# A change to a kernel

A Trainium2 kernel in raw Bass. Each change is traced through the code before it is run; then its result is given, and at the end why.

## The inputs

From the reference program:

~~~python
D_MODEL = 1024
BATCH = 1
SEQ = 512
DEPTH = 1
CHUNK = 64
Q_BLOCK = 128
POOL_WIDTH = D_MODEL // 2
POOL_WINDOWS = (2, 4, 8, 16)
N_POOL_GROUPS = len(POOL_WINDOWS)
POOL_GROUP = POOL_WIDTH // N_POOL_GROUPS
SB_HEAD_DIM = 64
SB_HEADS = (D_MODEL // 2) // SB_HEAD_DIM
SB_WIDTH = SB_HEADS * SB_HEAD_DIM
IN_WIDTH = POOL_WIDTH + 3 * SB_WIDTH
N_BRANCHES = 2
D_FF = 4 * D_MODEL
RMS_EPS = 1e-6
DEPTH_2 = 2
N_META = 16
N_A_LAYERS = DEPTH_2 // 2
N_B_LAYERS = DEPTH_2 - N_A_LAYERS
NORM_EPS = 1e-6
GDN_QK_HEADS = 8
GDN_V_HEADS = 16
GDN_DK = 128
GDN_DV = 128
GDN_CONV = 4
GDN_CHUNK = 64
GDN_QK_W = GDN_QK_HEADS * GDN_DK
GDN_V_W = GDN_V_HEADS * GDN_DV
GDN_CONV_W = 2 * GDN_QK_W + GDN_V_W
GDN_IN_W = GDN_CONV_W + GDN_V_W + 2 * GDN_V_HEADS
MLA_HEADS = 16
MLA_NOPE = 128
MLA_ROPE = 64
MLA_V = 128
MLA_Q_RANK = 256
MLA_KV_RANK = 128
MLA_QK = MLA_NOPE + MLA_ROPE
MLA_V_W = MLA_HEADS * MLA_V
MLA_IN_W = MLA_Q_RANK + MLA_V_W
ROPE_THETA = 10000.0
def setup_inputs(seed=0):
    out = dict(first_inputs(seed))
    for name, value in second_inputs(seed + 1).items():
        if name != "x":
            out[name + "_2"] = value
    return out
def setup_inputs(seed=0):
    import zlib
    import numpy as np
    out = dict(_drawn_inputs(seed))
    spreads = {}
    factors = {'pool_scale': 3.732,
     'b_gate': 8.0,
     'g_post_mix': 3.021,
     'g_pre_mlp': 3.278,
     'g_post_mlp': 3.426,
     'pre_norm_2': 2.696,
     'post_norm_2': 3.822,
     'gdn_out_norm_2': 5.064,
     'kv_norm_2': 5.725,
     'kv_latent_norm_2': 5.904,
     'mla_q_latent_norm_2': 8.0}
    for name, (base, spread) in spreads.items():
        noise = np.random.default_rng([zlib.crc32(name.encode()), seed]).standard_normal(out[name].shape)
        drawn = base * np.exp(spread * noise) if base else spread * noise
        out[name] = __import__('jax').numpy.asarray(drawn.astype(out[name].dtype))
    for name, factor in factors.items():
        out[name] = (out[name] * factor).astype(out[name].dtype)
    return out
~~~

## The kernel

This version passes the check below. Parts that the changes do not touch are left out, as marked.

~~~python
import concourse.bass as bass
import numpy as np
from concourse import mybir
from contextlib import ExitStack
F32 = mybir.dt.float32
FR = mybir.dt.float32r
BF16 = mybir.dt.bfloat16
ALU = mybir.AluOpType
ACT = mybir.ActivationFunctionType
AX = mybir.AxisListType
P = 128
D = 1024
KT = D // P
SEQ, META = 512, 16
T = META + SEQ
HALF = T // 2
PW = KT * P
RING = 4
AHEAD = 2
NG = 4
# ... lines 21 to 29 left out
P_BR = P_GATE + 8
P_OUT = P_BR + 8
P_FF = P_OUT + 8
P_GDN = P_FF + 64
P_KV = P_GDN + 64
# ... lines 35 to 41 stand in the diff
WIDTHS = (8, 4, 16, 8, 8, 8, 8, 8, 8, 8, 8, 1, 2, 1, 1, 16)
COL = {n: sum(WIDTHS[:i]) for i, n in enumerate(NAMES)}
NCOL = sum(WIDTHS)
(IDENT, TRI_U, NEG_TRI, NEG_ONES, ONES, MASK_SB, MASK_MLA, MEAN_D, MEAN_128, MEAN_256,
 NEG_TRIL_16, NEG_TRIU_16, META_LEVELS, LANE_LEVELS) = range(14)
# ... lines 47 to 76 left out
def build(nc, A, out):
    ctx = ExitStack()
    with ctx:
# ... lines 80 to 85 left out
        X = sb("x_res", KT * T)[:].rearrange("p (k t) -> p k t", k=KT)
# ... lines 87 to 121 left out
        F = sb("work", 9408)
        with nc.sbuf_tensor("y_split", [P, 2 * KT * T], FR) as yt:
            Y = yt[:].rearrange("p (h k t) -> p h k t", h=2, k=KT)
        OV = sb("ov", 2 * KT * T)
# ... lines 126 to 131 left out
        PS = ctx.enter_context(nc.psum_tensor("ps", [P, 8, 512], F32))
# ... lines 133 to 139 left out
        N2r = norm_scratch(OV, 0, SEQ)
# ... lines 141 to 172 left out
        accT = F[:, 0:KT * T].rearrange("p (k t) -> p k t", k=KT)
# ... lines 174 to 185 left out
        S = quad(OV, 7680)
# ... lines 187 to 211 left out
        qlat = tuple(v[:, 0:SEQ] for v in NK["tmp"])
        qsq = tuple(v[:, 0:SEQ] for v in NK["sq"])
        qrs = NK["sum"][:, 0:SEQ]
        ckv = AUX[:, 0:2 * T].rearrange("p (h t) -> p h t", h=2)
        cq = AUX[:, 2 * T:2 * T + 4 * SEQ].rearrange("p (h k t) -> p h k t", h=2, k=2)
# ... lines 217 to 222 left out
              OV[:, 912:1552].rearrange("p (c n) -> p c n", c=CHUNKS))
        rq = (OV[:, 528:1040], OV[:, 1040:1552])
        VT = OV[:, 1552:4112].rearrange("p (c n) -> p c n", c=CHUNKS)
        YM = yt[:, 4112:8208].rearrange("p (h k t) -> p h k t", h=2, k=4)
# ... lines 227 to 233 stand in the diff
                sems[name] = ctx.enter_context(nc.semaphore(name))
            return sems[name]
        landed = [sem(f"landed{i}") for i in range(RING)]
        hi_ready = sem("hi_ready")
        lo_ready = sem("lo_ready")
        used = sem("panel_used")
        def mat(i, n=P):
            return mats[0:n, i, 0:n]
        def col(name, i=0, n=P):
            return cols[0:n, COL[name] + i:COL[name] + i + 1]
        def turn(p, i, length):
            return p if i is None else p + i * length
        def split_high(act, p, i=None, length=0):
            s = p % RING
            rounds = 16 * (p // RING + 1)
            act.wait_ge(landed[s], rounds if i is None else rounds + i * (16 * length // RING))
            if p >= RING:
                act.wait_ge(used, turn(p - RING + 1, i, length))
            act.activation(wsp[:, s, 0, :], raw[:, s, :], ACT.Copy).then_inc(hi_ready, 1)
        def split_low(pool, p, i=None, length=0):
            s = p % RING
            pool.wait_ge(hi_ready, turn(p + 1, i, length))
            pool.tensor_tensor(wsp[:, s, 1, :], raw[:, s, :], wsp[:, s, 0, :].bitcast(F32),
                               ALU.subtract).then_inc(lo_ready, 1)
        def mm3(pe, o, wh, wl, xh, xl, start, stop):
            pe.matmul(o, wh, xh, start=start, stop=False)
            pe.matmul(o, wh, xl, start=False, stop=False)
            return pe.matmul(o, wl, xh, start=False, stop=stop)
# ... lines 262 to 266 left out
        def panel(p, kt):
            s = p % RING
            c = slice(kt * P, (kt + 1) * P)
            return wsp[:, s, 0, c], wsp[:, s, 1, c]
        def tile_512(pe, p, b, x, i=None, length=0, x_ready=None, signal=True):
            pe.wait_ge(lo_ready, turn(p + 1, i, length))
# ... lines 273 to 277 left out
            last.then_inc(used, 1)
        def tile_T(pe, p, b, x, i=None, length=0, x_ready=None):
            pe.wait_ge(lo_ready, turn(p + 1, i, length))
# ... lines 281 to 284 left out
            last.then_inc(used, 1)
        NORMS = ["n1", "nA", "n2", "nB", "n3", "nC", "n4", "nD"]
        SPLITS = ["n1", "n2", "n3", "n4", "n5"]
        SCALED = ["n1", "n3"]
        ADDS = ["nA", "nB", "nC", "nD"]
        ON_PE = ["n2", "n3", "n4"]
        ON_DVE = ["n1", "nA", "nB", "nC", "nD"]
        def nth(tag, k, per=KT, among=NORMS):
            return per * among.index(tag) + k
        def split_ready(tag, k):
            return sem("norm_lo"), nth(tag, k, among=SPLITS)
        POOL_ADDS = (3, 5, 7)
        DVE_ADDS = (0, 1, 2, 4, 6)
        def added(tag, k):
            if k in POOL_ADDS:
                return sem("norm_added_pool"), nth(tag, POOL_ADDS.index(k) + 1, len(POOL_ADDS), among=ADDS)
            return sem("norm_added"), nth(tag, DVE_ADDS.index(k) + 1, len(DVE_ADDS), among=ADDS)
        def squares_read(tag, k):
            if tag in ON_PE:
                return sem("norm_acc"), nth(tag, k + 1, among=ON_PE)
            return sem("norm_sum"), nth(tag, max(1, k), KT - 2, among=ON_DVE)
        def norm_square(act, tag, src, N, kt, ready=None):
            if ready is not None:
                act.wait_ge(*ready(kt))
            if kt >= 2:
                act.wait_ge(*squares_read(tag, kt - 2))
            act.activation(N["sq"][kt % 2], src(kt), ACT.Square).then_inc(sem("norm_sq"), 1)
        def norm_squares(act, tag, src, N, ready=None):
            for kt in range(KT):
                norm_square(act, tag, src, N, kt, ready)
        def norm_sum_step(dve, tag, N, kt):
            dve.wait_ge(sem("norm_sq"), nth(tag, kt + 1))
            if kt > 1:
                dve.wait_ge(*squares_read(tag, kt - 1))
            dve.tensor_tensor(N["sum"], N["sq"][0] if kt == 1 else N["sum"], N["sq"][kt % 2],
                              ALU.add).then_inc(sem("norm_sum"), 1)
        def norm_sum(dve, tag, N):
            for kt in range(1, KT - 1):
                norm_sum_step(dve, tag, N, kt)
        def norm_mean(pe, tag, N, wide, b=4, m=MEAN_D):
            if tag in ON_PE:
                for kt in range(KT):
                    pe.wait_ge(sem("norm_sq"), nth(tag, kt + 1))
                    for a in range(2 if wide else 1):
                        w = HALF if wide else SEQ
                        last = pe.matmul(PS[:, b + a, 0:w], mat(m), N["sq"][kt % 2][:, a * w:(a + 1) * w],
                                         start=kt == 0, stop=kt == KT - 1)
                    last.then_inc(sem("norm_acc"), 1)
                return
            pe.wait_ge(*squares_read(tag, KT - 2))
            parts = ((b, slice(0, HALF)), (b + 1, slice(HALF, T))) if wide else ((b, slice(0, SEQ)),)
            for bank_, r in parts:
                pe.matmul(PS[:, bank_, 0:r.stop - r.start], mat(m), N["sum"][:, r], start=True, stop=False,
                          skip_group_check=True)
            pe.wait_ge(sem("norm_sq"), nth(tag, KT))
            for bank_, r in parts:
                last = pe.matmul(PS[:, bank_, 0:r.stop - r.start], mat(m), N["sq"][(KT - 1) % 2][:, r],
                                 start=False, stop=True, skip_group_check=True)
            last.then_inc(sem("norm_mean"), 1)
        def norm_rsqrt(act, tag, N, wide, b=4, to=None):
            if tag in ON_PE:
                act.wait_ge(*squares_read(tag, KT - 1))
            else:
                act.wait_ge(sem("norm_mean"), nth(tag, 1, 1, among=ON_DVE))
            src = acc2(b) if wide else PS[:, b, :]
            dst = two(N["rs"]) if wide else N["rs"]
            act.activation(dst, src, ACT.Ln, bias=col("eps")).then_inc(sem("norm_ln"), 1)
            act.wait_ge(sem("norm_ln"), nth(tag, 1, 1))
            act.activation(N["rs"] if to is None else to, N["rs"], ACT.Exp, scale=-0.5).then_inc(sem("norm_rs"), 1)
        def norm_apply(dve, tag, src, gain, N, lo_at, need=None):
            dve.wait_ge(sem("norm_rs"), nth(need or tag, 1, 1))
            for kt in range(KT + 1):
# ... lines 357 to 359 left out
                    dve.scalar_tensor_tensor(out=N["tmp"][kt % 2], in0=src(kt), scalar=col(gain, kt),
                                             in1=N["rs"], op0=ALU.mult, op1=ALU.mult)\
                       .then_inc(sem("norm_scaled"), 1)
                if kt:
                    dve.wait_ge(sem("norm_hi"), nth(tag, kt, among=SPLITS))
                    dve.tensor_tensor(lo_at(1, kt - 1), N["tmp"][(kt - 1) % 2],
                                      lo_at(0, kt - 1).bitcast(F32), ALU.subtract)\
                       .then_inc(sem("norm_lo"), 1)
        def norm_high(act, tag, N, at):
            for kt in range(KT):
                act.wait_ge(sem("norm_scaled"), nth(tag, kt + 1, among=SCALED))
                act.activation(at(0, kt), N["tmp"][kt % 2], ACT.Copy).then_inc(sem("norm_hi"), 1)
        def norm_add(dve, tag, src, gain, N, c, rs):
            dve.wait_ge(sem("norm_rs"), nth(tag, 1, 1))
            for kt in range(KT):
                if kt >= 2:
                    dve.wait_ge(*added(tag, kt - 2))
                dve.scalar_tensor_tensor(out=N["tmp"][kt % 2], in0=src(kt), scalar=col(gain, kt),
                                         in1=rs, op0=ALU.mult, op1=ALU.mult)\
                   .then_inc(sem("norm_branch"), 1)
                if kt in DVE_ADDS:
                    dve.wait_ge(sem("norm_branch"), nth(tag, kt + 1, among=ADDS))
                    dve.tensor_tensor(X[:, kt, c], X[:, kt, c], N["tmp"][kt % 2], ALU.add)\
                       .then_inc(sem("norm_added"), 1)
            dve.wait_ge(*added(tag, KT - 1))
        def gained_high(act, tag, kt, dst, src, gain, ready=None):
            if ready is not None:
                act.wait_ge(*ready)
            act.activation(dst, src, ACT.Copy, scale=col(gain, kt)).then_inc(sem("norm_hi"), 1)
        def gained_low(dve, tag, kt, dst, src, gain, hi):
            dve.wait_ge(sem("norm_hi"), nth(tag, kt + 1, among=SPLITS))
            dve.scalar_tensor_tensor(out=dst, in0=src, scalar=col(gain, kt), in1=hi.bitcast(F32),
                                     op0=ALU.mult, op1=ALU.subtract).then_inc(sem("norm_lo"), 1)
        def norm_add_odd(pool, tag, N, c):
            for kt in POOL_ADDS:
                pool.wait_ge(sem("norm_branch"), nth(tag, kt + 1, among=ADDS))
                pool.tensor_tensor(X[:, kt, c], X[:, kt, c], N["tmp"][1], ALU.add)\
                    .then_inc(sem("norm_added_pool"), 1)
        REAL, ALL = slice(META, T), slice(0, T)
# ... lines 399 to 423 left out
        def sigmoid(act, count, buf, out_ap):
            act.wait_ge(sem("sig_min"), count)
            act.activation(buf, buf, ACT.Ln, bias=1.0).then_inc(sem("sig_ln"), 1)
            act.wait_ge(sem("sig_ln"), count)
            act.activation(out_ap, buf, ACT.Exp, scale=-1.0).then_inc(sem("sigmoid"), 1)
        def carry_wait(pe, n):
            if n < P:
                pe.ldweights(mats_b[:, 0, :], tile_position=(0, 0))
        def joined(ap, l, odd):
            if len(ap.shape) == 2:
                return ap.rearrange("p (q two b) -> p q two b", two=2, b=2 ** l)[:, :, odd, :]
# ... lines 435 to 440 stand in the diff
            for q in range(4):
                sp.dma_start(X[:, 2 * q:2 * q + 2, META:T], A["x"][:, 2 * q:2 * q + 2, :]).then_inc(sem(f"x_in{q}"), 16)
            sp.dma_start(cols[:, :], A["cols"]).then_inc(sem("consts_in"), 16)
            sp.dma_start(mats[:, 0:NEG_TRIL_16, :], A["mats"][:, 0:NEG_TRIL_16, :]).then_inc(sem("consts_in"), 16)
            for p in range(RING):
                sp.dma_start(raw[:, p, :], A["w"][p]).then_inc(landed[p], 16)
            sp.dma_start(wp_raw, A["w_pool"]).then_inc(sem("small_in"), 16)
            sp.dma_start(wba_raw, A["w_ba"]).then_inc(sem("small_in"), 16)
            sp.dma_start(X[:, :, 0:META], A["meta"]).then_inc(sem("late_in"), 16)
            sp.dma_start(conv_w[:, :], A["conv"]).then_inc(sem("late_in"), 16)
            sp.dma_start(rows_ab[:, :], A["rows"]).then_inc(sem("late_in"), 16)
            sp.dma_start(mats[:, NEG_TRIL_16:NMAT, :], A["mats"][:, NEG_TRIL_16:NMAT, :])\
              .then_inc(sem("late_in"), 16)
            def refill(p, i=None, length=0):
                sp.wait_ge(lo_ready, turn(p + 1, i, length))
                src = A["w"][p + RING] if i is None else \
                    A["w"][bass.ds(i * length + (p + RING), 1)].rearrange("a p n -> p (a n)")
                sp.dma_start(raw[:, p % RING, :], src).then_inc(landed[p % RING], 16)
# ... lines 459 to 461 left out
            def gdn_group(g, first):
                def weights(j):
                    refill(turn(*gdn_panel(j, g)))
                def m_out(c):
                    sp.wait_ge(sem("g_m1"), gst(g, CHUNKS, ORDER.index(c) + 1))
                    if not first:
                        sp.wait_ge(sem("lanes_moved"), gst(g, ROWS_IN, 0))
# ... lines 469 to 477 left out
                if first:
                    sp.wait_ge(sem("ba_dve"), 7)
                    sp.dma_start(g_home.rearrange("a p t -> p a t"), decay_split.bitcast(F32))\
                      .then_inc(sem("rows_moved"), 16)
                    sp.wait_ge(sem("rows_moved"), 16)
# ... lines 483 to 490 left out
                sp.wait_ge(sem("lanes_moved"), gst(g, ROWS_IN, M_OUT))
                if not first:
                    sp.wait_ge(sem("g_t16"), gst(g, LATER, 0))
# ... lines 494 to 496 left out
                if g < NG - 1:
                    sp.wait_ge(sem("g_gr2"), gst(g, LATER, 0))
                    decays_in(g + 1)
                sp.wait_ge(sem("g_lane"), gst(g, LANE_OPS, LANE_OPS))
                sp.dma_start(w_home[0], lane_w).then_inc(sem("lanes_moved"), 16)
                sp.dma_start(w_home[1], lane_wt).then_inc(sem("lanes_moved"), 16)
                sp.wait_ge(sem("lanes_moved"), gst(g, ROWS_IN, W_OUT))
                for a, dst in enumerate((row_w, row_wt)):
                    sp.dma_start(dst.rearrange("p (a j) -> p a j", j=BLK),
# ... lines 506 to 508 left out
                    weights(j)
            gdn_groups(gdn_group)
            rest = STREAM - RING - (P_KV - RING)
            with sp.Fori(0, rest // RING) as i:
                for s in range(RING):
# ... lines 514 to 523 stand in the diff
                split_low(pool, p)
            with pool.Fori(0, (P_FF - P_PAIR) // RING) as i:
                for j in range(RING):
                    split_low(pool, P_PAIR + AHEAD + j, i, RING)
            norm_add_odd(pool, "nA", N1, REAL)
            pool.memset(F[:, 0:KT * SEQ], 0.0).then_inc(sem("acc_zero"), 1)
            with pool.Fori(0, (P_GDN - P_FF) // RING) as i:
                for j in range(RING):
                    split_low(pool, P_FF + AHEAD + j, i, RING)
            norm_add_odd(pool, "nB", N1, REAL)
            pool.memset(F[:, 0:KT * T], 0.0).then_inc(sem("acc_zero"), 1)
            def gdn_group(g, first):
                def low(j):
                    p, i, length = gdn_panel(j, g)
                    split_low(pool, p + AHEAD, i, length)
                w, wt = lane(lane_w), lane(lane_wt)
                def eliminate(k):
                    n = BLK - 1 - k
                    tmp = lane_tmp[:, 0:n * k].rearrange("p (i j) -> p i j", j=k)
# ... lines 543 to 548 left out
                    pool.tensor_tensor(below, below, tmp, ALU.subtract).then_inc(sem("g_lane"), 1)
# ... lines 550 to 580 left out
                if not first:
                    pool.wait_ge(sem("z_lo"), gst(g, 4, 0))
# ... lines 583 to 589 left out
                pool.tensor_tensor(TN[0][0:META, :, 0:META],
                                   mats[0:META, IDENT:IDENT + 1, 0:META].to_broadcast([META, HG, META]),
                                   C0[0][0:META, :, 0:META], ALU.subtract).then_inc(sem("g_t0"), 1)
# ... lines 593 to 601 left out
            for t in range(5):
                split_low(pool, P_KV - 4 + AHEAD + t)
            norm_add_odd(pool, "nC", NK, ALL)
            pool.memset(F[:, 0:KT * T], 0.0).then_inc(sem("acc_zero"), 1)
            for p in range(P_KV + AHEAD + 1, P_MLA + AHEAD):
                split_low(pool, p)
            def mla_group(g, first):
                for j in range(MLA_FIRST if first else 12):
# ... lines 610 to 618 stand in the diff
            norm_squares(act, "n1", lambda k: X[:, k, REAL], N1, ready=lambda k: (sem(f"x_in{k // 2}"), 16))
            act.wait_ge(sem("consts_in"), 32)
            act.activation(ones_r[:, 0, :], mats[:, NEG_TRI, :], ACT.Copy).then_inc(sem("const_act"), 1)
            act.activation(ones_r[:, 1, :], mats[:, NEG_ONES, :], ACT.Copy).then_inc(sem("const_act"), 1)
# ... lines 623 to 625 left out
            for p in range(AHEAD):
                split_high(act, p)
            norm_rsqrt(act, "n1", N1, False)
            norm_high(act, "n1", N1, hs(REAL))
# ... lines 630 to 636 left out
            def pool_front(g):
                act.wait_ge(used, P_U + g + 1)
# ... lines 639 to 646 left out
            def pool_back(g):
                act.wait_ge(sem("pool_scaled"), g + 1)
                act.activation(Y[:, 0, g, REAL], pool_r[g % 2], ACT.Copy).then_inc(sem("pool_y"), 1)
# ... lines 650 to 654 left out
            def pair(i, first=False):
                front = P_PAIR + 5 * i
                for j, dst in enumerate((qf, kf, vf)):
                    if j == 2 or not first and j:
                        split_high(act, front + AHEAD + j)
                    act.wait_ge(used, front + j + 1)
# ... lines 661 to 663 left out
                for j in range(2):
# ... lines 665 to 668 left out
                    for k in range(5):
                        if k < 4:
# ... lines 671 to 674 left out
                            act.activation(ab, PS[:, 7 - k, P * (3 - k):SEQ], ACT.Abs).then_inc(sem("att_abs"), 1)
                        if k:
                            c8, _, ab = step(k - 1)
                            act.wait_ge(sem("att_e"), c8)
                            act.activation(ab, ab, ACT.Ln, bias=1.0).then_inc(sem("att_ln"), 1)
                        if k < 4:
                            c8, _, ab = step(k)
                            act.wait_ge(sem("att_abs"), c8)
                            act.activation(ab, ab, ACT.Exp, scale=-1.0).then_inc(sem("att_e"), 1)
# ... lines 684 to 693 left out
                    if j == 0:
                        act.wait_ge(used, front + 4)
# ... lines 696 to 698 left out
                act.wait_ge(used, front + 5)
# ... lines 700 to 703 left out
                for j, b in enumerate((2, 3)):
                    r = slice(64 * j, 64 * j + 64)
                    act.activation(Y[r, 0, 4 + i, REAL], PS[r, b, :], ACT.Copy).then_inc(sem("o_hi"), 1)
# ... lines 707 to 712 left out
            for j in range(8):
# ... lines 714 to 716 left out
                act.wait_ge(used, P_GATE + j + 1)
# ... lines 718 to 797 left out
            def gdn_group(g, first):
# ... lines 799 to 820 left out
                    act.activation(two(l2r[t % 2]), acc2(6), ACT.Ln, bias=col("eps")).then_inc(sem("l2_ln"), 1)
                    act.wait_ge(sem("l2_ln"), c)
                    act.activation(l2r[t % 2], l2r[t % 2], ACT.Exp, scale=-0.5).then_inc(sem("l2_rs"), 1)
                def decays(c):
# ... lines 825 to 829 left out
                    for h in range(HG):
                        act.activation(e[:, h, :], PS[0:n, DECAY_BANK[c], h * P:h * P + n], ACT.Abs,
                                       scale=1.0 if c else -1.0,
                                       bias=smg[0:n, 2, c, h:h + 1]).then_inc(sem("g_eabs"), 1)
# ... lines 834 to 930 left out
                    act.activation(RO[:, :, 0:n], bank(2, n), ACT.Ln, bias=col("eps")).then_inc(sem("g_oln"), 1)
# ... lines 932 to 986 left out
            act.dma_start(X[:, 2:KT, :], x_home[:, 2:KT, :]).then_inc(sem("x_in1"), 16)
# ... lines 988 to 990 left out
            act.wait_ge(sem("g_gr2"), LATER * NG)
# ... lines 992 to 1001 left out
            act.activation(NK["sq"][0], rt[1], ACT.Square).then_inc(sem("lat_act"), 1)
            split_high(act, P_KV + 5)
            act.wait_ge(sem("lat_pe"), 1)
            act.activation(two(rt[0]), acc2(0), ACT.Ln, bias=col("eps")).then_inc(sem("lat_act"), 1)
            act.wait_ge(sem("lat_act"), 2)
            act.activation(rt[0], rt[0], ACT.Exp, scale=-0.5).then_inc(sem("lat_act"), 1)
            act.wait_ge(sem("lat_dve"), 6)
            act.activation(qsq[0], qlat[0], ACT.Square).then_inc(sem("lat_act"), 1)
            act.wait_ge(sem("lat_dve"), 7)
            act.activation(ckv[:, 0, :], rt[1], ACT.Copy).then_inc(sem("lat_act"), 1)
            act.activation(gate_rs, NK["rs"][:, META:T], ACT.Copy).then_inc(sem("lat_act"), 1)
            split_high(act, P_KV + 6)
            act.wait_ge(sem("lat_dve"), 9)
            act.activation(qsq[1], qlat[1], ACT.Square).then_inc(sem("lat_act"), 1)
            act.wait_ge(sem("lat_pe"), 2)
            act.activation(qrs, PS[:, 3, :], ACT.Ln, bias=col("eps")).then_inc(sem("lat_act"), 1)
            act.wait_ge(sem("lat_act"), 8)
            act.activation(qrs, qrs, ACT.Exp, scale=-0.5).then_inc(sem("lat_act"), 1)
# ... lines 1020 to 1023 left out
            def mla_group(g, first):
# ... lines 1025 to 1029 left out
                def exp_z(t):
# ... lines 1031 to 1033 left out
                    act.activation(mzsig, mz[t], ACT.Exp, scale=-1.0).then_inc(sem("sig_exp"), 1)
# ... lines 1035 to 1040 left out
                if not first:
                    for t in range(4):
                        act.activation(YM[:, 0, t, :], mz[t], ACT.Copy).then_inc(sem("z_hi"), 1)
                split_ahead(2)
                p, i, length = mla_panel(2, g)
                act.wait_ge(used, turn(p + 1, i, length))
# ... lines 1047 to 1051 left out
                for u in range(18):
# ... lines 1053 to 1064 left out
                    if 1 <= u <= 16 and u % 2 == 0:
# ... lines 1066 to 1069 left out
                        act.activation(PT[1][0:META, 0, :], PS[0:META, 3, 0:P], ACT.Copy)\
# ... lines 1071 to 1079 left out
                    if u in (3, 5, 7, 9):
                        sigmoid(act, nth_mz(g, (u - 3) // 2), mzsig, mzsig)
                    if u >= 2 and u % 2 == 0:
                        split_ahead(4 + u // 2)
            mla_loop(act, mla_group)
# ... lines 1085 to 1094 stand in the diff
                return ap.unsqueeze(2).to_broadcast([n, HG, w])
            def mat_h(i, n):
                return mats[0:n, i, 0:n].unsqueeze(1).to_broadcast([n, HG, n])
            def pairs(ap, n, w):
                return ap.unsqueeze(2).to_broadcast([n, 2, 2, w])
# ... lines 1100 to 1105 left out
            norm_sum(dve, "n1", N1)
# ... lines 1107 to 1189 left out
            for m in range(8):
                b = m % 2
                dve.wait_ge(used, P_BR + m + 1)
# ... lines 1193 to 1209 left out
            dve.wait_ge(sem("norm_rs"), nth("nA", 1, 1))
# ... lines 1211 to 1213 left out
                dve.scalar_tensor_tensor(out=N1["tmp"][k % 2], in0=mixf[:, k, :], scalar=col("g_post_mix", k),
                                         in1=N1["rs"], op0=ALU.mult, op1=ALU.mult)\
                   .then_inc(sem("norm_branch"), 1)
                if k in DVE_ADDS:
                    dve.wait_ge(sem("norm_branch"), nth("nA", k + 1, among=ADDS))
                    dve.tensor_tensor(X[:, k, REAL], X[:, k, REAL], N1["tmp"][k % 2], ALU.add)\
                       .then_inc(sem("norm_added"), 1)
# ... lines 1221 to 1225 left out
            dve.wait_ge(sem("norm_rs"), nth("n2", 1, 1))
# ... lines 1227 to 1233 left out
                    dve.scalar_tensor_tensor(out=relu[b], in0=PS[:, m % 4, :], scalar=0.0, in1=N1["rs"],
                                             op0=ALU.max, op1=ALU.mult).then_inc(sem("ff_relu"), 1)
# ... lines 1236 to 1483 left out
                       .then_inc(sem("z_lo"), 1)
# ... lines 1485 to 1490 left out
                        dve.wait_ge(sem("out_half"), gst(g, 4, m // 2 + 1 - 4))
# ... lines 1492 to 1563 left out
                    dve.wait_ge(sem("out_half"), 4 * (NG - 1) + m // 2 + 1)
# ... lines 1565 to 1573 left out
            dve.wait_ge(sem("norm_rs"), nth("nC", 1, 1))
# ... lines 1575 to 1577 left out
                dve.scalar_tensor_tensor(out=NK["tmp"][k % 2], in0=accT[:, k, :], scalar=col("post_norm_0", k),
                                         in1=NK["rs"], op0=ALU.mult, op1=ALU.mult)\
                   .then_inc(sem("norm_branch"), 1)
                if k in DVE_ADDS:
                    dve.wait_ge(sem("x_in1" if k > 1 else "x_in0"), 32)
                    dve.wait_ge(sem("norm_branch"), nth("nC", k + 1, among=ADDS))
                    dve.tensor_tensor(X[:, k, :], X[:, k, :], NK["tmp"][k % 2], ALU.add).then_inc(sem("norm_added"), 1)
# ... lines 1585 to 1589 left out
            dve.memset(tiny[:, 8:9], 0.0).then_inc(sem("m_add"), 8)
# ... lines 1591 to 1593 left out
            dve.wait_ge(sem("norm_rs"), nth("n4", 1, 1))
            dve.tensor_tensor(two(rt[1]), acc2(0), two(NK["rs"]), ALU.mult).then_inc(sem("lat_dve"), 1)
# ... lines 1596 to 1603 left out
            dve.tensor_tensor(krope, rk[0], NK["rs"], ALU.mult).then_inc(sem("lat_dve"), 1)
            def scaled_latent(t):
                dve.wait_ge(used, P_KV + 3 + t + 1)
                dve.tensor_tensor(qlat[t], PS[:, 6 + t, :], NK["rs"][:, META:T], ALU.mult).then_inc(sem("lat_dve"), 1)
# ... lines 1608 to 1623 left out
            def low_y(t, count):
                dve.wait_ge(sem("z_hi"), count)
                dve.tensor_tensor(YM[:, 1, t, :], mz[t], YM[:, 0, t, :].bitcast(F32), ALU.subtract)\
                   .then_inc(sem("z_lo"), 1)
            def mla_group(g, first):
                def panel_used(j):
                    p, i, length = mla_panel(j, g)
                    dve.wait_ge(used, turn(p + 1, i, length))
# ... lines 1632 to 1658 left out
                def gate_y(t):
                    dve.wait_ge(sem("z_silu"), gst(g, 4, 16 + t + 1))
                    dve.wait_ge(sem("m_oev"), gst(g, 16, UNITS.index((t, 3 if t % 2 == 0 else 1)) + 1))
                    dve.tensor_tensor(mz[t], QN[:, t, :], mz[t], ALU.mult).then_inc(sem("z_y"), 1)
                def add_out(m):
                    if m % 2:
                        panel_used(7 + m // 2)
                    else:
                        dve.wait_ge(sem("out_half"), gst(g, 4, 4 * NG + m // 2 + 1 - 4))
                    dve.wait_ge(sem("m_add"), gst(g, 8, m + 1 - 8))
                    dve.tensor_tensor(accT[:, m, REAL], accT[:, m, REAL], PS[:, FILL[m % 2], :], ALU.add)\
                       .then_inc(sem("m_add"), 1)
# ... lines 1671 to 1706 left out
                    if u in (10, 11):
                        gate_y(11 - u)
                gate_y(3)
                gate_y(2)
# ... lines 1711 to 1727 stand in the diff
                return PS[0:n, b, h * P:h * P + w]
            def pool_map(g):
                pe.wait_ge(sem("wp_lo"), 2)
                pe.wait_ge(sem("pool_lo"), g + 1)
                if g:
                    pe.wait_ge(sem("pool_scaled"), g)
                c = slice(g * P, (g + 1) * P)
                mm3(pe, PS[:, 3, :], wp_s[:, 0, c], wp_s[:, 1, c], pool_c[g % 2][0], pool_c[g % 2][1], True, True)\
                    .then_inc(sem("pool_mm"), 1)
            pe.wait_ge(sem("consts_in"), 32)
            norm_mean(pe, "n1", N1, False)
            pe.wait_ge(lo_ready, P_U + 2)
            for kt in range(KT):
                pe.wait_ge(*split_ready("n1", kt + 1))
                for m in range(2):
                    last = mm3(pe, PS[:, m, :], *panel(P_U + m, kt), HS[:, 0, kt, REAL], HS[:, 1, kt, REAL],
                               kt == 0, kt == KT - 1)
                    if kt == KT - 1:
                        last.then_inc(used, 1)
# ... lines 1747 to 1750 left out
            def gate_part(p, b, k0, k1):
                if k0 == 0:
                    pe.wait_ge(lo_ready, p + 1)
# ... lines 1754 to 1756 left out
                if k1 == KT:
                    last.then_inc(used, 1)
            def pair(i, first=False):
# ... lines 1760 to 1772 left out
                def scores(j):
                    r = slice(64 * j, 64 * j + 64)
                    for k in range(4):
# ... lines 1776 to 1780 left out
                        pe.matmul(PS[:, 4 + st, P * st:P * st + P], mats_b[:, 0, :], mats_b[:, 1, :],
                                  start=False, stop=True, skip_group_check=True).then_inc(sem("z_ready"), 1)
# ... lines 1783 to 1857 left out
                        pe.wait_ge(sem("norm_sq"), nth("n2", kt + 1))
# ... lines 1859 to 1907 left out
            def gdn_group(g, first):
                def ready(j):
# ... lines 1910 to 2187 left out
                            pe.wait_ge(sem("z_lo"), gst(g, 4, kt + 1 - 4))
                        last = mm3t(pe, 6, *part(12 + m // 2, 4 * (m % 2) + kt), YX, kt, kt == 0, kt == 3)
                    if k1 == 4:
                        last.then_inc(used if m % 2 else sem("out_half"), 1)
                for c in range(CHUNKS):
# ... lines 2193 to 2230 left out
                    if c:
                        pe.wait_ge(sem("g_qd"), later)
                        pe.wait_ge(sem("g_store"), at - 1)
                        for h in range(HG):
                            pe.matmul(quads(4, h, P, n), S[:, h, :], QD[:, h, 0:n], start=h == 0, stop=False,
                                      skip_group_check=True)
# ... lines 2237 to 2264 left out
                            pe.wait_ge(sem("z_lo"), 4 * NG - 4 + kt + 1)
                        last = mm3t(pe, 2 * half, *panel(P_KV - 4 + t, 4 * half + kt), YX, kt, kt == 0, kt == 3)
                    last.then_inc(used if half else sem("out_half"), 1)
            norm_mean(pe, "nC", NK, True)
            pe.wait_ge(lo_ready, P_KV + 3)
            pe.wait_ge(sem("norm_rs"), nth("nC", 1, 1))
# ... lines 2271 to 2276 left out
                pe.wait_ge(sem("norm_sq"), nth("n4", kt + 1))
# ... lines 2278 to 2281 left out
            pe.wait_ge(sem("norm_ln"), nth("n4", 1, 1))
# ... lines 2283 to 2295 left out
            def mla_group(g, first):
# ... lines 2297 to 2317 left out
                        pe.wait_ge(sem("m_add"), gst(g, 8, m - 1))
                    for kt in range(4):
                        if m == 0:
                            pe.wait_ge(sem("z_lo"), gst(g, 4, 16 - 4 + kt + 1))
                        last = mm3(pe, PS[:, FILL[m % 2], :], *part(7 + m // 2, 4 * (m % 2) + kt),
                                   YM[:, 0, kt, :], YM[:, 1, kt, :], kt == 0, kt == 3)
                    last.then_inc(used if m % 2 else sem("out_half"), 1)
# ... lines 2325 to 2330 left out
                if not first:
                    pe.wait_ge(sem("z_copy"), gst(g, 4, 16))
                    pe.wait_ge(sem("m_add"), gst(g, 8, 0))
# ... lines 2334 to 2349 left out
                last.then_inc(used, 1)
                if first:
                    pe.wait_ge(sem("lat_dve"), 13)
                for q in range(2):
# ... lines 2354 to 2364 left out
                    last.then_inc(used, 1)
# ... lines 2366 to 2386 left out
                def mask_scores(u):
                    bank_, lo_, hi_ = key_parts(u)[-1]
                    pe.matmul(PS[:, bank_, hi_ - lo_ - P:hi_ - lo_], mats_b[:, 0, :], mats_b[:, 2, :],
                              start=False, stop=True, skip_group_check=True).then_inc(sem("m_s"), 1)
                for u in range(18):
# ... lines 2392 to 2397 left out
                    if 1 <= u <= 16:
# ... lines 2399 to 2404 left out
                        for c in range(i + 2):
# ... lines 2406 to 2410 left out
                            last = pe.transpose(dst, PR[b][:, o:o + n], mat(IDENT))
# ... lines 2412 to 2421 left out
                                             PT[b][0:n, c, :], start=c == 0, stop=c == i + 1)
                        last.then_inc(sem("m_o"), 1)
                j = (MLA_FIRST if first else 12) - 1
                panel_split(j)
# ... lines 2426 to 2446 stand in the diff
        return np.ascontiguousarray(x.T.reshape(-1, P, x.shape[0]).transpose(1, 0, 2))
    def tiles(w):
        k, m = w.shape
        return w.reshape(k // P, P, m // P, P).transpose(2, 1, 0, 3)
    def whole(w):
        return tiles(w).reshape(-1, P, PW)
    def packed(w):
# ... lines 2454 to 2456 left out
        return t.reshape(-1, P, PW)
# ... lines 2458 to 2460 left out
    out.append(win[0:4])
# ... lines 2462 to 2480 left out
    out.append(whole(win[:, 0:256]))
# ... lines 2482 to 2486 left out
    for g in range(NG):
        h = slice(4 * g, 4 * g + 4)
        out.append(packed(np.concatenate([up[:, h, 0].reshape(128, 512), up[:, h, 1].reshape(128, 512)], axis=1)))
        r = qup[:, h, 128:192]
        swapped = np.concatenate([r[:, :, 32:64], r[:, :, 0:32]], axis=2)
        out.append(packed(np.concatenate([r.reshape(256, 256), swapped.reshape(256, 256)], axis=1)))
        out.append(packed(qup[:, h, 0:128].reshape(256, 512)))
        out.append(whole(win[:, 256 + 512 * g:256 + 512 * (g + 1)]))
        if g:
# ... lines 2496 to 2502 stand in the diff
        return v.reshape(-1, P).T
    inv = (1.0 / np.arange(1, 17)).astype(np.float32)
    vec = [column(f["g_pre_mix"]), column(f["pool_scale"]), column(f["b_gate"]), column(f["g_post_mix"]),
           column(f["g_pre_mlp"]), column(f["g_post_mlp"]), column(f["pre_norm_2"][0]),
           column(f["post_norm_2"][0]), column(f["pre_norm_2"][1]), column(f["post_norm_2"][1]),
           column(f["kv_norm_2"]), column(f["kv_latent_norm_2"]), column(f["mla_q_latent_norm_2"][0]),
           column(f["gdn_out_norm_2"][0]), np.full((P, 1), 1e-6, np.float32), np.tile(inv, (P, 1))]
    conv = f["gdn_conv_w_2"][0].T.reshape(32, P, 4)
    order = [t for g in range(NG) for t in (8 + 2 * g, 9 + 2 * g, 2 * g, 2 * g + 1,
                                            16 + 4 * g, 17 + 4 * g, 18 + 4 * g, 19 + 4 * g)]
    conv = conv[order].transpose(1, 0, 2).reshape(P, NG * 32)
    rows = np.tile(np.concatenate([f["gdn_a_log_2"][0], f["gdn_dt_bias_2"][0]]), (P, 1))
    a, b = np.arange(P)[:, None], np.arange(P)[None, :]
    one = np.ones((P, P))
    mats = [a == b, a <= b, -1.0 * (a >= b), -one, one, np.where(a >= b, -1e30, 0.0),
# ... lines 2518 to 2546 left out
~~~

## The check

Each version is built for the chip and then run in the instruction-level simulator with its race detector on. The run must end, and the outputs must be finite and agree with the reference within bounds. A version can fail by a data race, a semaphore race, a deadlock, NaN or inf, wrong values, a read of memory that it has not written, or a refusal by the build. The simulator fills memory that was never written with NaN and refuses most reads of bytes that still belong to an earlier tile. The race detector takes semaphore waits and drains, with what follows from them, as order. Queue order serves between TensorE's matmuls and transposes, except in the row-tile case below; on another engine it does not order a compute instruction's write after an earlier compute instruction's read, whatever the distance. It also counts as data races, when nothing orders them, two engines on one PSUM bank and 32-partition quadrant, reads included; two matmuls from different row tiles of one tiling mode into one bank and quadrant; and two Pool instructions in which different Q7 cores both read or both write the same 16 partitions, the cores being counted from each operand's start partition. A wait on an engine's compute instruction covers its earlier compute instructions. Most reads of SBUF or PSUM bytes last written under another tensor's name are refused, padding included.

## Change 1, to the kernel above

~~~diff
--- before.py
+++ after.py
@@ -35,7 +35,7 @@
 P_MLA = P_KV + 5
 MLA_FIRST = 8
 PANELS = P_MLA + 48
-STREAM = PANELS + AHEAD
+STREAM = PANELS
 NAMES = ("g_pre_mix", "pool_scale", "b_gate", "g_post_mix", "g_pre_mlp", "g_post_mlp",
          "pre_norm_0", "post_norm_0", "pre_norm_1", "post_norm_1", "kv_norm",
          "kv_latent_norm", "q_latent_norm", "out_norm", "eps", "inverse")
@@ -227,7 +227,11 @@
         mz = (qs_f[:, 0:SEQ], qs_f[:, SEQ:2 * SEQ], spare[:, 1280:1792], spare[:, 128:640])
         mzsig = wba_f[:, 0:SEQ]
         FILL = (5, 1)
-        TAIL = (4, 6, 5, 1)
+        TAIL = (4, 6, 5, 1, 2, 3)
+        def tail_bank(h, m):
+            return PS[:, TAIL[(KT * h + m) % len(TAIL)], 0:SEQ // 2]
+        def tail_rs(h):
+            return PS[:, 0, SEQ // 2:SEQ] if h else PS[:, 7, 0:SEQ // 2]
         sems = {}
         def sem(name):
             if name not in sems:
@@ -435,6 +439,28 @@
             return ap.rearrange("p h (q two b) -> p h q two b", two=2, b=2 ** l)[:, :, :, odd, :]
         def gst(i, n, k):
             return i * n + k
+        TAIL_HALVES = (slice(0, SEQ // 2), slice(SEQ // 2, SEQ))
+        def real(r):
+            return slice(META + r.start, META + r.stop)
+        def tail_out(h, m):
+            return sem("out_half"), 4 * NG + 4 * (NG - 1) + KT * h + m + 1
+        def tail_added(h, m):
+            return sem("m_add"), 8 * NG + KT * h + m + 1
+        def tail_sq(h, k):
+            return sem("norm_sq"), nth("nD", KT * h + k + 1)
+        def tail_sum(h, k):
+            return sem("norm_sum"), nth("nD", (KT - 2) * h + max(1, k), KT - 2, among=ON_DVE)
+        def tail_mean(h):
+            return sem("norm_mean"), nth("nD", h + 1, 1, among=ON_DVE)
+        def tail_root(name, h):
+            return sem(name), nth("nD", h + 1, 1)
+        def tail_branch(h, k):
+            return sem("norm_branch"), nth("nD", KT * h + k + 1, among=ADDS)
+        def tail_done(h, k):
+            if k in POOL_ADDS:
+                return sem("norm_added_pool"), nth("nD", len(POOL_ADDS) * h + POOL_ADDS.index(k) + 1,
+                                                   len(POOL_ADDS), among=ADDS)
+            return sem("norm_added"), nth("nD", len(DVE_ADDS) * h + DVE_ADDS.index(k) + 1, len(DVE_ADDS), among=ADDS)
         block = ctx.enter_context(nc.Block())
         @block.sync
         def _(sp):
@@ -514,10 +540,11 @@
                     refill(P_KV - RING + s, i, RING)
             for p in range(P_KV - RING + rest // RING * RING, STREAM - RING):
                 refill(p)
-            for k in range(KT):
-                sp.wait_ge(*added("nD", k))
-                sp.dma_start(out[:, k, :], X[:, k, META:T]).then_inc(sem("stored"), 16)
-            sp.wait_ge(sem("stored"), 16 * KT)
+            for h, r in enumerate(TAIL_HALVES):
+                for k in range(KT):
+                    sp.wait_ge(*tail_done(h, k))
+                    sp.dma_start(out[:, k, r], X[:, k, real(r)]).then_inc(sem("stored"), 16)
+            sp.wait_ge(sem("stored"), 2 * 16 * KT)
         @block.gpsimd
         def _(pool):
             for p in range(P_PAIR + AHEAD):
@@ -610,9 +637,13 @@
                     p, i, length = mla_panel(j, g)
                     split_low(pool, p + AHEAD, i, length)
             mla_loop(pool, mla_group)
-            for t in range(4):
-                split_low(pool, PANELS - 4 + AHEAD + t)
-            norm_add_odd(pool, "nD", N2r, REAL)
+            for p in range(PANELS - 4 + AHEAD, PANELS):
+                split_low(pool, p)
+            for h, r in enumerate(TAIL_HALVES):
+                for k in POOL_ADDS:
+                    pool.wait_ge(*tail_branch(h, k))
+                    pool.tensor_tensor(X[:, k, real(r)], X[:, k, real(r)], N2r["tmp"][1][:, r], ALU.add)\
+                        .then_inc(sem("norm_added_pool"), 1)
         @block.scalar
         def _(act):
             act.preload_act_table_set("natural_log_exp_and_others")
@@ -1085,10 +1116,27 @@
             act.wait_ge(sem("z_y"), 32)
             for t in range(4):
                 act.activation(YM[:, 0, t, :], mz[t], ACT.Copy).then_inc(sem("z_hi"), 1)
-            for t in range(4):
-                split_high(act, PANELS - 4 + AHEAD + t)
-            norm_squares(act, "nD", lambda k: accT[:, k, REAL], N2r, ready=lambda k: (sem("m_add"), 8 * NG + k + 1))
-            norm_rsqrt(act, "nD", N2r, False, to=PS[:, 7, :])
+            for p in range(PANELS - 4 + AHEAD, PANELS):
+                split_high(act, p)
+            def tail_square(h, k):
+                r = TAIL_HALVES[h]
+                act.wait_ge(*tail_added(h, k))
+                if k >= 2:
+                    act.wait_ge(*tail_sum(h, k - 2))
+                act.activation(N2r["sq"][k % 2][:, r], accT[:, k, real(r)], ACT.Square).then_inc(sem("norm_sq"), 1)
+            def tail_rsqrt(h):
+                r = TAIL_HALVES[h]
+                act.wait_ge(*tail_mean(h))
+                act.activation(N2r["rs"][:, r], PS[:, 0, r], ACT.Ln, bias=col("eps")).then_inc(sem("norm_ln"), 1)
+                act.wait_ge(*tail_root("norm_ln", h))
+                act.activation(tail_rs(h), N2r["rs"][:, r], ACT.Exp, scale=-0.5).then_inc(sem("norm_rs"), 1)
+            for k in range(KT):
+                tail_square(0, k)
+            for k in range(KT):
+                tail_square(1, k)
+                if k == 1:
+                    tail_rsqrt(0)
+            tail_rsqrt(1)
         @block.vector
         def _(dve):
             def heads(ap, n, w):
@@ -1711,17 +1759,47 @@
             mla_loop(dve, mla_group)
             for t in range(4):
                 low_y(t, 28 + t + 1)
-            for m in range(8):
-                if m % 2:
-                    dve.wait_ge(used, PANELS - 4 + m // 2 + 1)
-                else:
-                    dve.wait_ge(sem("out_half"), 4 * NG + 4 * (NG - 1) + m // 2 + 1)
-                dve.wait_ge(sem("m_add"), 24 + m + 1)
-                dve.tensor_tensor(accT[:, m, REAL], accT[:, m, REAL], PS[:, TAIL[m % 4], :], ALU.add)\
-                   .then_inc(sem("m_add"), 1)
+            def tail_add(h, m):
+                c = real(TAIL_HALVES[h])
+                dve.wait_ge(*tail_out(h, m))
+                if h == 0:
+                    dve.wait_ge(sem("m_add"), 24 + m + 1)
+                dve.tensor_tensor(accT[:, m, c], accT[:, m, c], tail_bank(h, m), ALU.add).then_inc(sem("m_add"), 1)
+            def tail_sum_step(h, k):
+                r = TAIL_HALVES[h]
+                total = N2r["sum"][:, r]
+                dve.wait_ge(*tail_sq(h, k))
+                if k > 1:
+                    dve.wait_ge(*tail_sum(h, k - 1))
+                dve.tensor_tensor(total, N2r["sq"][0][:, r] if k == 1 else total, N2r["sq"][k % 2][:, r],
+                                  ALU.add).then_inc(sem("norm_sum"), 1)
+            def tail_norm(h, k):
+                r = TAIL_HALVES[h]
+                c, tmp = real(r), N2r["tmp"][k % 2][:, r]
+                dve.wait_ge(*tail_root("norm_rs", h))
+                if k >= 2:
+                    dve.wait_ge(*tail_done(h, k - 2))
+                dve.scalar_tensor_tensor(out=tmp, in0=accT[:, k, c], scalar=col("post_norm_1", k),
+                                         in1=tail_rs(h), op0=ALU.mult, op1=ALU.mult)\
+                   .then_inc(sem("norm_branch"), 1)
+                if k in DVE_ADDS:
+                    dve.wait_ge(*tail_branch(h, k))
+                    dve.tensor_tensor(X[:, k, c], X[:, k, c], tmp, ALU.add).then_inc(sem("norm_added"), 1)
+            for m in range(KT):
+                tail_add(0, m)
                 if m >= 2:
-                    norm_sum_step(dve, "nD", N2r, m - 1)
-            norm_add(dve, "nD", lambda k: accT[:, k, REAL], "post_norm_1", N2r, REAL, PS[:, 7, :])
+                    tail_sum_step(0, m - 1)
+            for m in range(KT):
+                tail_add(1, m)
+                if m >= 2:
+                    tail_sum_step(1, m - 1)
+                if 3 <= m < KT - 1:
+                    tail_norm(0, m - 3)
+            for k in range(KT - 4, KT):
+                tail_norm(0, k)
+            for k in range(KT):
+                tail_norm(1, k)
+            dve.wait_ge(*tail_done(1, KT - 1))
         @block.tensor
         def _(pe):
             def quads(b, h, n, w):
@@ -2426,21 +2504,35 @@
                 pe.matmul(PS[:, 7, 0:2], part(j, 0)[0], cq[:, 0, 0, 0:2],
                           start=True, stop=True).then_inc(used, 1)
             mla_loop(pe, mla_group)
-            for t in range(4):
-                pe.wait_ge(lo_ready, PANELS - 4 + t + 1)
-                for half in range(2):
-                    m = 2 * t + half
-                    if m >= 4:
-                        pe.wait_ge(sem("m_add"), 32 + m - 3)
-                    elif m >= 2:
-                        pe.wait_ge(sem("m_add"), 24 + m + 5)
-                    for kt in range(4):
-                        if m == 0:
-                            pe.wait_ge(sem("z_lo"), 28 + kt + 1)
-                        last = mm3(pe, PS[:, TAIL[m % 4], :], *panel(PANELS - 4 + t, 4 * half + kt),
-                                   YM[:, 0, kt, :], YM[:, 1, kt, :], kt == 0, kt == 3)
-                    last.then_inc(used if half else sem("out_half"), 1)
-            norm_mean(pe, "nD", N2r, False)
+            def tail_tile(h, m):
+                r = TAIL_HALVES[h]
+                n = KT * h + m
+                if n >= len(TAIL):
+                    pe.wait_ge(*tail_added(0, n - len(TAIL)))
+                elif n in (2, 3):
+                    pe.wait_ge(sem("m_add"), 24 + n + 5)
+                if h == 0 and m % 2 == 0:
+                    pe.wait_ge(lo_ready, PANELS - 4 + m // 2 + 1)
+                for kt in range(4):
+                    if h == 0 and m == 0:
+                        pe.wait_ge(sem("z_lo"), 28 + kt + 1)
+                    last = mm3(pe, tail_bank(h, m), *panel(PANELS - 4 + m // 2, 4 * (m % 2) + kt),
+                               YM[:, 0, kt, r], YM[:, 1, kt, r], kt == 0, kt == 3)
+                last.then_inc(sem("out_half"), 1)
+            def tail_average(h):
+                r = TAIL_HALVES[h]
+                pe.wait_ge(*tail_sum(h, KT - 2))
+                pe.matmul(PS[:, 0, r], mat(MEAN_D), N2r["sum"][:, r], start=True, stop=False, skip_group_check=True)
+                pe.wait_ge(*tail_sq(h, KT - 1))
+                pe.matmul(PS[:, 0, r], mat(MEAN_D), N2r["sq"][(KT - 1) % 2][:, r], start=False, stop=True,
+                          skip_group_check=True).then_inc(sem("norm_mean"), 1)
+            for m in range(KT):
+                tail_tile(0, m)
+            for m in range(KT):
+                tail_tile(1, m)
+                if m == 1:
+                    tail_average(0)
+            tail_average(1)
 def host_layout(inp):
     f = {k: np.asarray(v) for k, v in inp.items()}
     def feature_major(x):
@@ -2496,7 +2588,6 @@
             out.append(mla_out(g - 1))
         out.append(np.zeros((1, P, PW), np.float32))
     out.append(mla_out(NG - 1))
-    out.append(np.zeros((AHEAD, P, PW), np.float32))
     w = np.concatenate(out, axis=0)
     assert w.shape[0] == STREAM
     def column(v):
~~~

### Trace

1. Hunks in order.
- `STREAM = PANELS`: two padding panels are dropped.
- `TAIL` grows to banks 4, 6, 5, 1, 2, 3. `tail_bank` gives 256 columns of a bank; `tail_rs` gives bank 7 columns 0:256 or bank 0 columns 256:512.
- Helpers set the counts of `out_half`, `m_add`, `norm_sq`, `norm_sum`, `norm_mean`, `norm_ln`, `norm_rs`, `norm_branch`, `norm_added` and `norm_added_pool`.
- SP: 16 half-row stores.
- Pool: two last splits, then six half adds on `X`.
- ACT: two last splits, 16 half squares, two roots.
- DVE: 16 half adds, 12 sum steps, 16 half norms.
- PE: 16 tiles of 256 columns, with two averages into bank 0.
- Host: the zero panels go.

2. Does the shorter stream still load each panel? `rest` = PANELS - P_KV = 5 + 48 = 53. The loop makes 13 trips and refills p = P_KV-4 .. P_KV+47. The remainder is `range(P_KV+48, P_KV+49)`, one refill, which loads P_KV+52 = PANELS-1. The host array loses exactly AHEAD panels, so `assert w.shape[0] == STREAM` holds if it held before.

3. Splits: the loop consumes panels up to PANELS-5 and splits AHEAD of that, up to PANELS-3. ACT and Pool then run `range(PANELS - 4 + AHEAD, PANELS)`: PANELS-2 and PANELS-1. Split PANELS-1 waits `used` >= PANELS-4, which the loop's panels give. Tail tiles no longer increment `used`; is any wait left on it? The waits removed are DVE's `PANELS - 4 + m // 2 + 1` and those of splits PANELS and PANELS+1. No printed wait above PANELS-4 is left. PE waits `lo_ready` PANELS-3, -2, -1 and PANELS at m = 0, 2, 4, 6, and PANELS splits give that last value. Nothing overwrites `wsp` afterwards, so half 1 may reread the panels.

4. Base counts. `out_half` has 16 from the first part and 12 from three MLA groups: 28. `tail_out(0,0)` = 29, `tail_out(1,7)` = 44, and PE makes 16 increments. `m_add` has 8 + 24 = 32; `tail_added(0,0)` = 33 and `tail_added(1,7)` = 48.
Norm counts: `norm_sq` 57..72. `norm_sum` is 24 + 6h + k, 25..36, and DVE steps k = 1..6 per half. `norm_mean` 5, 6. `norm_ln` and `norm_rs` 8, 9. `norm_branch` 25..40. `norm_added` 16..25 and `norm_added_pool` 10..15. Each counter has one incrementing engine in the tail. `stored` reaches 16 * 16 = 256, the full total waited for.

5. Reuse of tile banks. Tile n = 6 writes bank 4 after `tail_added(0, 0)` = 33, the add that read bank 4. Tile n = 8 (h = 1, m = 0) writes bank 5 after n = 2's add. Tile n = 15 writes `TAIL[3]` = 1 after n = 9's add, also bank 1. The Trainium skill (PSUM) asks for order by bank and quadrant, and a column split would not suffice; here the whole bank is handed over.

6. Tiles n = 4 and 5 take new banks 2 and 3 with no wait of their own. Could MLA evacuations from those banks still run? Before tile 0 PE waits `z_lo` >= 29. That is DVE's `low_y(0, 29)`, which waited `z_hi` >= 29, the first ACT copy after the loop (16 + 12 = 28 earlier). So PE has behind it all earlier ACT and DVE instructions, whatever bank they read. Banks 2, 3 and 0 are free, and Pool cannot touch PSUM.

7. Bank 0. `tail_average(0)` writes columns 0:256; ACT's Ln reads them after `norm_mean` 5. `tail_average(1)` writes the other half with `start=True`, clearing the bank's bits. Could it meet Ln(0)? It waits `tail_sum(1, 6)`; that step waited `tail_sq(1, 6)`, which ACT issues after `tail_rsqrt(0)`, itself issued at k == 1. Completion of that square covers Ln(0). The data of half 0 has been read by then.
ACT then reads columns 256:512, waits `norm_ln` 9 and overwrites them with the root. That wait orders the write after its own read. DVE reads bank 0 only after `norm_rs` 9. PE is finished and ACT issues nothing more.

8. Bank 7. ACT writes it once after `norm_mean` 5, which covers older PE writes there; older DVE accesses lie behind PE's `tail_sum` wait. DVE reads it from `tail_norm(0, k)` after `norm_rs` 8. No tile uses bank 7, so tiles of half 1 may run alongside.

9. SBUF scratch. `tail_square(h,2)` writes `sq[0]` after `tail_sum(h,0)`, clamped to step 1, which read both buffers. k = 3 has the same value; k = 4 waits step 2; k = 7 waits step 5, the last reader of `sq[1]` before it. PE reads `sum` and `sq[1]` of half 0 while ACT and DVE write only columns 256:512. `sum` accumulates with a wait on the preceding step. The first square lands on old MLA bytes in `OV`; it waits `m_add` 33, hence `out_half` 29, hence all earlier PE reads, and ACT and DVE reads by step 6.
`tmp` of half 0 is now written while PE still runs tiles. PE reads `YM` in `y_split` and `wsp`; `N2r` is built from `OV`. The body of `norm_scratch` is left out. Only half 0's columns are written, and their squares and average have finished.

10. `tmp` turnover: k = 2 waits add 0, k = 5 waits Pool's add of k = 3, k = 7 waits Pool's k = 5. `tail_norm(1,0)` and `(1,1)` use other columns. Each DVE `X` add waits its own `norm_branch`; Pool waits the same. `accT` read in `tail_norm` is behind `norm_rs`, whose chain includes the squares and adds of k = 0..7. `tail_add(1,m)` has no wait on the old accumulation, but `tail_add(0,7)` already waited `m_add` 32.

11. Could the interleaving lock?
- PE runs tiles 0..9, then average(0). That needs sum(0,6) and sq(0,7), both fed by tiles 0..7.
- DVE then runs add(1,0), add(1,1), add(1,2), sum(1,1). Tile (1,2) follows average(0), already satisfiable. sq(1,1) precedes `tail_rsqrt(0)` on ACT.
- At m = 3 DVE needs sq(1,2), which waits step (1,1), done at m = 2, and comes after rsqrt(0). `tail_norm(0,0)` then finds its root.
- m = 3..6 do norms 0..3; `range(4, 8)` does 4..7. Norm (0,5) needs Pool's k = 3, whose branch came at m = 6.
- At m = 7 sum(1,6) precedes average(1), rsqrt(1) and norms (1,0..7). Every wait is on earlier work.

12. Operands and values. `real` gives 16:272 and 272:528 within T = 528. Each DVE instruction has one PSUM tensor input; Pool has SBUF only; ACT writes fp32 PSUM. Each tile is a closed group of 12 matmuls, 256 columns in one bank. Panel index `4 * (m % 2) + kt` equals the old `4 * half + kt`. The mean still adds squares 0..6 through `sum` and square 7 directly. Stores wait `tail_done` for the same half and row, so all outputs are covered.

13. No fault was found. The riskiest new access is PE's write to banks 2, 3 and 0 without a wait of its own; `pe.wait_ge(sem("z_lo"), 28 + kt + 1)` closes the MLA side, and the chain through `tail_sq(1, 6)` closes bank 0 between halves. What remains unseen is `norm_scratch` and the MLA lines left out. The forecast is a pass.

Verdict before the run: it passes the check (chance of passing: 90 in 100).

### Result

The version passed the check. It also gave the right result on a Trainium2 chip.

## Why change 1 passed

A near version failed with a data race:

~~~text
PsumBankConflict: PSUM bank conflict (core 0): PE WRITE(ps) and the earlier DVE READ(ps) both use PSUM bank 4, partitions 0-31, and nothing orders them: the earlier instruction is DVE instruction #1639 and engine PE is only synchronized with DVE instructions through #1638.
Prior Instruction I-7333 : DVE TensorTensor wait:S[m_add]>=25 out=[dt.float32@work_set+16:[[9408, 128], [1, 256]]] in=[dt.float32@work_set+16:[[9408, 128], [1, 256]], dt.float32@ps_set+2048:[[4096, 128], [1, 256]]] op=AluOpType.add  update:S[m_add]++1
[cut]
~~~

From that version to this one:

~~~diff
--- before.py
+++ after.py
@@ -228,8 +228,9 @@
         mzsig = wba_f[:, 0:SEQ]
         FILL = (5, 1)
-        TAIL = (4, 6, 5, 1)
+        TAIL = (4, 6, 5, 1, 2, 3)
         def tail_bank(h, m):
-            o = 256 * (m // 4)
-            return PS[:, TAIL[m % 4], o:o + 256]
+            return PS[:, TAIL[(KT * h + m) % len(TAIL)], 0:SEQ // 2]
+        def tail_rs(h):
+            return PS[:, 0, SEQ // 2:SEQ] if h else PS[:, 7, 0:SEQ // 2]
         sems = {}
         def sem(name):
@@ -1129,5 +1130,5 @@
                 act.activation(N2r["rs"][:, r], PS[:, 0, r], ACT.Ln, bias=col("eps")).then_inc(sem("norm_ln"), 1)
                 act.wait_ge(*tail_root("norm_ln", h))
-                act.activation(PS[:, 7, r], N2r["rs"][:, r], ACT.Exp, scale=-0.5).then_inc(sem("norm_rs"), 1)
+                act.activation(tail_rs(h), N2r["rs"][:, r], ACT.Exp, scale=-0.5).then_inc(sem("norm_rs"), 1)
             for k in range(KT):
                 tail_square(0, k)
@@ -1780,5 +1781,5 @@
                     dve.wait_ge(*tail_done(h, k - 2))
                 dve.scalar_tensor_tensor(out=tmp, in0=accT[:, k, c], scalar=col("post_norm_1", k),
-                                         in1=PS[:, 7, r], op0=ALU.mult, op1=ALU.mult)\
+                                         in1=tail_rs(h), op0=ALU.mult, op1=ALU.mult)\
                    .then_inc(sem("norm_branch"), 1)
                 if k in DVE_ADDS:
@@ -2506,11 +2507,11 @@
             def tail_tile(h, m):
                 r = TAIL_HALVES[h]
-                if h:
-                    pe.wait_ge(*tail_added(0, m))
-                else:
-                    if m % 2 == 0:
-                        pe.wait_ge(lo_ready, PANELS - 4 + m // 2 + 1)
-                    if m in (2, 3):
-                        pe.wait_ge(sem("m_add"), 24 + m + 5)
+                n = KT * h + m
+                if n >= len(TAIL):
+                    pe.wait_ge(*tail_added(0, n - len(TAIL)))
+                elif n in (2, 3):
+                    pe.wait_ge(sem("m_add"), 24 + n + 5)
+                if h == 0 and m % 2 == 0:
+                    pe.wait_ge(lo_ready, PANELS - 4 + m // 2 + 1)
                 for kt in range(4):
                     if h == 0 and m == 0:
~~~

The easiest break is one PSUM bank passing from a DVE add to a later PE tile. Six tiles fill banks 4, 6, 5, 1, 2 and 3. From n = 6 on, `pe.wait_ge(*tail_added(0, n - len(TAIL)))` holds the tile until the add that read the same bank has finished: tile 6 waits `m_add` >= 33, tile 15 waits 42. Tiles 4 and 5 need no such wait in the tail, as banks 2 and 3 are new there and the `z_lo` >= 29 wait covers the older work.

The near version put m = 4 in bank 4 again, at columns 256:512 (`o = 256 * (m // 4)`), and in half 0 waited on `m_add` only for `m in (2, 3)`. The message's DVE add I-7333 waits `m_add` >= 25 and reads `ps_set+2048` for 256 columns, which is bank 4 and the add of (0, 0). PE was synchronized only through #1638, one instruction short. The PE instruction is cut from the message; tile (0, 4) is the likely partner.

The deciding rule is the checker's, as the message states it, and the Trainium skill's page on PSUM says the same: guard by bank and quadrant, since disjoint columns of one bank still collide. This version runs both a new ring of whole banks and a wait matched to it. It was right on the chip too.

The trace in hindsight. The forecast was right. Step 5 decided it: it matched tiles 6, 8 and 15 to the adds of 0, 2 and 9 and rejected a column split as protection. Step 13 is false in "PE's write to banks 2, 3 and 0 without a wait of its own" as to bank 0: `tail_average` first waits `tail_sum(h, KT - 2)`, `norm_sum` 30 and then 36. Step 12 is too broad in "Each DVE instruction has one PSUM tensor input": the sum steps and the adds into `X` have none, and only `tail_add` and the scaling in `tail_norm` have one, so the limit of one still holds. The other counts recompute as written. Step 9 left the body of `norm_scratch` open. Step 6 argued from `z_lo` 29 rather than from the left-out MLA lines. The result shows no fault from either on the runs made.

To carry over. When tiles are halved and a ring of PSUM banks is reused, pair each tile's write with the last read of the whole bank and find the wait between them; placing the halves in different columns of one bank gives no order.
